# A change to a kernel

A Trainium2 kernel in raw Bass. Each change is traced through the code before it is run; then its result is given, and at the end why.

## The inputs

From the reference program:

~~~python
D_MODEL = 1024
BATCH = 1
SEQ = 512
DEPTH = 2
GRID_W = 64
CTX_LEN = 256
BRANCH = 256
MIX_WIDTH = 4 * BRANCH
CONV_K = 3
ATT_HEADS = 4
ATT_KV_HEADS = 2
HEAD_DIM = 64
ROPE_THETA = 10000.0
Q_BLOCK = 128
HG_HEADS = 4
HG_DK = BRANCH // HG_HEADS
HG_DV = BRANCH // HG_HEADS
HG_CHUNK = 64
FN_GROUPS = 4
FN_DIM = BRANCH // FN_GROUPS
EPS = 1e-6
IN_SPLITS = (256, 256, 256, 256,
             256, 128, 128, 256,
             256, 256, 256, 256, 256,
             256, 256)
IN_COLS = 3584
DEPTH_2 = 1
MEM_LEN = 256
ATTN_HEADS = 8
ATTN_KV_HEADS = 2
ATTN_HEAD_DIM = 64
ATTN_GROUP = ATTN_HEADS // ATTN_KV_HEADS
WINDOW = 128
ATTN_BLOCK = 128
DN_HEADS = 4
DN_HEAD_K = 128
DN_HEAD_V = 128
DN_CONV = 5
DN_CHUNK = 64
N_DIRS = 2
CROSS_HEADS = 4
CROSS_HEAD_DIM = D_MODEL // CROSS_HEADS
D_FF = -(-8 * D_MODEL // (3 * 256)) * 256
ATTN_WIDTH = ATTN_HEADS * ATTN_HEAD_DIM
DN_WIDTH = DN_HEADS * DN_HEAD_V
MIX_WIDTH_2 = ATTN_WIDTH + DN_WIDTH
_drawn_inputs = setup_inputs
def setup_inputs(seed=0):
    out = dict(first_inputs(seed))
    for name, value in second_inputs(seed + 1).items():
        if name != "x":
            out[name + "_2"] = value
    return out
def setup_inputs(seed=0):
    import zlib
    import numpy as np
    out = dict(_drawn_inputs(seed))
    spreads = {}
    factors = {'ctx': 6.41,
     'q_norm_g': 8.0,
     'k_norm_g': 8.0,
     'hgrn_lb': 4.22,
     'hgrn_norm_g': 2.711,
     'g_dn_out_2': 4.08,
     'attn_sink_2': 41.129,
     'g_mix_post_2': 3.407,
     'g_cross_pre_2': 4.478,
     'g_mem_2': 2.889,
     'g_cross_post_2': 12.92,
     'g_ffn_pre_2': 10.842,
     'g_ffn_post_2': 22.671}
    for name, (base, spread) in spreads.items():
        noise = np.random.default_rng([zlib.crc32(name.encode()), seed]).standard_normal(out[name].shape)
        drawn = base * np.exp(spread * noise) if base else spread * noise
        out[name] = __import__('jax').numpy.asarray(drawn.astype(out[name].dtype))
    for name, factor in factors.items():
        out[name] = (out[name] * factor).astype(out[name].dtype)
    return out
~~~

## The kernel

This version passes the check below. Parts that the changes do not touch are left out, as marked.

~~~python
from contextlib import ExitStack
import numpy as np
import concourse.bass as bass
from concourse import mybir
F32 = mybir.dt.float32
F32R = mybir.dt.float32r
I32 = mybir.dt.int32
ALU = mybir.AluOpType
ACT = mybir.ActivationFunctionType
AX = mybir.AxisListType
P = 128
D = 1024
KT = D // P
LAT, CTX = 512, 256
TOK = LAT + CTX
CH = 128
NCH, NLAT = TOK // CH, LAT // CH
EPS = 1e-6
DEPTH = 2
HD = 64
RING = 5
# ... lines 22 to 25 left out
HQ, HZ, FF, FB, HI, AQ, AK, AV, AZ, FU, FZ, CB, CZ, CC, CV = 0, 2, 4, 6, 8, 10, 12, 13, 14, 16, 18, 20, 22, 24, 26
NPROJ = 28
MIX = [CB, CB + 1, AZ, AZ + 1, HZ, HZ + 1, FZ, FZ + 1]
CTX_TILES_LAST = (FF, FF + 1, FB, FB + 1, HI, HI + 1, AK, AV)
N_MOD = 3 * KT
MOD_FIRST = 2 * KT
N_GATE = N_MOD - MOD_FIRST
FOURIER_CHUNKS = {0: NLAT + 1, 1: NLAT}
def chunk_plan():
# ... lines 35 to 41 stand in the diff
    plan["end"] = at
    return plan
PLAN = chunk_plan()
def where(stage, n):
    if stage == "mod1":
        return PLAN["proj0"] + 2 * n
    if stage == "gate0":
        return PLAN["proj0"] + 2 * N_MOD + 3 * (n // 2) + n % 2
    if stage == "proj0":
# ... lines 51 to 57 stand in the diff
        chunks[name], chunk_at[name], tile_at[name] = n, c, t
        c, t = c + n, t + tiles
    return chunks, chunk_at, tile_at
# ... lines 61 to 67 left out
CONST_COLS, N_CONST = table([("ident", P), ("ones", P), ("ones_head", P), ("rot_pair", P), ("cos", LAT), ("sin", LAT),
# ... lines 69 to 71 left out
PAR_COLS, N_PAR = table([("c", 2 * KT), ("norm_g", DEPTH * KT), ("b_mod", DEPTH * N_MOD), ("conv_w", DEPTH * 6),
                         ("q_g", DEPTH), ("k_g", DEPTH), ("lb", 8), ("hg_g", DEPTH * 2), ("final_g", KT),
                         ("g_mix_pre", KT), ("conv2", 60), ("a_log", 8), ("dt_bias", 8), ("g_dn", 1), ("sink", 8),
                         ("g_mix_post", KT), ("g_cross_pre", KT), ("g_mem", KT), ("g_cross_post", KT),
                         ("g_ffn_pre", KT), ("g_ffn_post", KT)])
SPLIT_STREAM = [where(name, n) for name in SPLIT_CHUNKS for n in range(SPLIT_CHUNKS[name])]
# ... lines 78 to 84 stand in the diff
EVAC = evacuation_plan()
N_LAYER0, N_LAYER1, N_MEM, N_FINAL, N_MIX_PRE, N_MIX_POST, N_CROSS_PRE, N_CROSS_POST, N_FFN_PRE, N_FFN_POST = range(10)
# ... lines 87 to 90 left out
def build(nc, tokens, mem, positions, weights, const_d, const2_d, par_d, out):
    with ExitStack() as ctx:
        def sb(name, shape, dt=F32):
            return ctx.enter_context(nc.sbuf_tensor(name, shape, dt))
        def sem(name):
            return ctx.enter_context(nc.semaphore(name))
# ... lines 97 to 106 left out
        with ExitStack() as same_place:
            bufs = {n: same_place.enter_context(nc.sbuf_tensor(n, shape, F32)) for n, shape in shapes.items()}
        rounded_bufs = {n: sb(n + "_r", shape, F32R) for n, shape in shapes.items()}
        xn, proj, ring, const, work, scratch, state, qe_2, conv_tmp = bufs.values()
        def as_r(ap):
            return bass.AP(tensor=rounded_bufs[ap.tensor.name], offset=ap.offset, ap=ap.ap)
# ... lines 113 to 115 left out
        small = sb("small", [P, 520])
        wide_ps = ctx.enter_context(nc.psum_tensor("wide_ps", [P, 2, 1024], F32))
        pair_ps = ctx.enter_context(nc.psum_tensor("pair_ps", [P, 1024], F32))
        duo_ps = ctx.enter_context(nc.psum_tensor("duo_ps", [P, 1024], F32))
        xn_t = xn[:, :].rearrange("p (k t) -> p k t", k=KT)
        cst = {n: const[:, a:b] for n, (a, b) in CONST_COLS.items()}
        prm = {n: par[:, a:b] for n, (a, b) in PAR_COLS.items()}
# ... lines 123 to 146 left out
        chunk_used = sem("chunk_used")
        evacuated = sem("evacuated")
# ... lines 149 to 211 left out
        def mod_row_sb(n):
# ... lines 213 to 215 left out
            return proj[:, CV + 1, at:at + 2 * P] if n < KT + N_MOD // 2 else qe_2[:, at:at + 2 * P]
# ... lines 217 to 221 left out
        ft_bank = lambda s, j: wide_ps[:, j, :] if s else duo_ps[:, 512 * j:512 * j + 512]
        def lead_tile(k):
            return conv_tmp[:, :] if k == 2 else work[:, k, :]
# ... lines 225 to 231 stand in the diff
        spot = [0]
        def place(n):
# ... lines 234 to 239 left out
        cst2 = {n: const2[:, a:b] for n, (a, b) in CONST2_COLS.items()}
        key_c = place(KT * CTX).rearrange("p (k t) -> p k t", k=KT)
        val_c = place(2 * D).rearrange("p (t n) -> p t n", t=2)
# ... lines 243 to 246 left out
        y_2 = xn_t[:, :, 0:LAT]
        pos_i = state_flat[:, 0:LAT].bitcast(I32)
        conv_y = [state_flat[:, 0:LAT], qe_2[:, 0:LAT]]
# ... lines 250 to 254 left out
        def hidden_lead(t):
            return flat[:, (22 + t) * LAT:(23 + t) * LAT] if t < 20 else cst[("cos", "sin")[t - 20]]
        quad = lambda m: wide_ps[:, m // 2 % 2, 512 * (m % 2):512 * (m % 2) + 512]
# ... lines 258 to 264 stand in the diff
        g_soft = g_end
        xn_flat, work_flat = xn[:, :], work[:, :, :].rearrange("p n t -> p (n t)")
# ... lines 267 to 310 left out
        const2_landed, mem_landed, pos_landed = sem("const2_landed"), sem("mem_landed"), sem("pos_landed")
# ... lines 312 to 315 left out
        rp_rot, rp_ready = sem("rp_rot"), sem("rp_ready")
        v2_ps, v2_ready = sem("v2_ps"), sem("v2_ready")
# ... lines 318 to 324 stand in the diff
        dn_y_ps, dn_y, dn_z_ps, dn_t = (sem(n) for n in ("dn_y_ps", "dn_y", "dn_z_ps", "dn_t"))
        dn_p_ps, dn_p, dn_c_ps, dn_c, dn_r = (sem(n) for n in ("dn_p_ps", "dn_p", "dn_c_ps", "dn_c", "dn_r"))
# ... lines 327 to 334 left out
        def _(sp):
            sp.dma_start(par[:, :], par_d).then_inc(par_landed, 16)
            lead = 4 * RING
            for c in range(lead):
                if c >= RING:
                    sp.wait_ge(chunk_used, c - RING + 1)
# ... lines 341 to 347 left out
            with sp.Fori(0, turns) as turn:
                for s in range(RING):
                    sp.wait_ge(chunk_used, turn * RING + (lead - RING + s + 1))
                    sp.dma_start(ring[:, s, :], weights[turn * RING + (lead + s)]).then_inc(landed[s], 16)
            for c in range(lead + turns * RING, PLAN["end"]):
                sp.wait_ge(chunk_used, c - RING + 1)
# ... lines 354 to 358 left out
        def _(pool):
            def link(ins):
                pool_count[0] += 1
                ins.then_inc(pool_chain, 1)
                pool.wait_ge(pool_chain, pool_count[0])
# ... lines 364 to 368 left out
            def split(src, lead, done):
                lead_count[0] += 1
                pool.tensor_copy(as_r(lead), src).then_inc(lead_ready, 1)
                pool.wait_ge(lead_ready, lead_count[0])
                pool.tensor_tensor(as_r(src), src, as_r(lead).bitcast(F32), ALU.subtract).then_inc(done, 1)
            def split_weights(stage, chunks=None):
                for n in chunks or range(SPLIT_CHUNKS[stage]):
                    c, m = where(stage, n), SPLIT_AT[stage] + n
                    pool.wait_ge(w_lead_ready, m + 1)
                    wt = ring[:, c % RING, :]
                    pool.tensor_tensor(as_r(wt), wt, as_r(w_lead[:, m % 2, :]).bitcast(F32), ALU.subtract).then_inc(w_split, 1)
# ... lines 380 to 388 left out
            def conv(ly, j):
                w = width(ly, CB)
                taps = prm["conv_w"].rearrange("p (l t j) -> p l t j", l=DEPTH, t=3)
                cb, cc, cv, cz, tmp = proj[:, CB + j, 0:w], proj[:, CC + j, 0:w], proj[:, CV + j, 0:w], proj[:, CZ + j, 0:w], conv_tmp[:, 0:w]
                pool.wait_ge(evacuated, EVAC[f"proj{ly}"] + NPROJ)
                link(pool.tensor_tensor(cc, cc, cv, ALU.mult))
                link(pool.tensor_scalar(cv, cc, taps[:, ly, 1, j:j + 1], None, ALU.mult))
                for tap, to, frm in ((0, 1, 0), (2, 0, 1)):
                    link(pool.tensor_scalar(tmp, cc, taps[:, ly, tap, j:j + 1], None, ALU.mult))
                    for a, b in pieces(w):
                        n = b - a - 1
                        link(pool.tensor_tensor(cv[:, a + to:a + to + n], cv[:, a + to:a + to + n],
                                                tmp[:, a + frm:a + frm + n], ALU.add))
                link(pool.tensor_tensor(cv, cv, cb, ALU.mult))
                pool.tensor_tensor(cb, cv, cz, ALU.mult).then_inc(conv_out, 1)
                pool.wait_ge(conv_out, 2 * ly + j + 1)
            def key_products(ly, j):
                n, w = 2 * ly + j, width(ly, HQ)
                pool.wait_ge(hg_gate, 4 * ly + 2 * j + 2)
                pool.tensor_tensor(key_sum(j)[:, 0:w], hg_k(j, 0)[:, 0:w], hg_k(j, 1)[:, 0:w], ALU.add).then_inc(hg_sum, 1)
                pool.wait_ge(hg_sum, n + 1)
                pool.tensor_tensor(key_sum(j)[:, 0:w], key_sum(j)[:, 0:w], proj[:, HQ + j, 0:w], ALU.mult).then_inc(hg_qk, 1)
            for ly in range(DEPTH):
                split_weights(f"proj{ly}")
                for j in range(2):
                    key_products(ly, j)
                    conv(ly, j)
                split_mix(ly)
            split_weights("proj_2")
            for n, c in enumerate(DN_CHUNKS):
                q = tile_2[:, DQ2:DQ2 + 4, c * CH:(c + 1) * CH]
                pool.wait_ge(dn_kq_ps, n + 1)
                for d in range(2):
                    if c == chunk_at(d, 0):
# ... lines 423 to 427 left out
            for n, c in enumerate(DN_CHUNKS):
                for d in range(2):
                    pool.wait_ge(dn_x, 2 * n + d + 1)
                    qk = dn_qk(dn_unit(d, chunk_at(d, c)))
                    pool.tensor_tensor(qk, qk, cst2[f"tri{d}"].unsqueeze(1).broadcast_to([P, 4, CH]), ALU.mult).then_inc(dn_qk_ready, 1)
# ... lines 433 to 456 left out
        def _(act):
            act_count = [0]
            def link(ins):
                act_count[0] += 1
                ins.then_inc(act_chain, 1)
                act.wait_ge(act_chain, act_count[0])
            logs_loaded = [False]
            def logs_and_exps():
                if not logs_loaded[0]:
                    act.preload_act_table_set("natural_log_exp_and_others")
                    logs_loaded[0] = True
# ... lines 468 to 470 left out
            def inverse_root(dst, src, scale, done):
                logs_and_exps()
                link(act.activation(dst, src, ACT.Ln, bias=eps[:, 0:1], scale=scale))
                act.activation(dst, dst, ACT.Exp, scale=-0.5).then_inc(done, 1)
# ... lines 475 to 478 left out
            def mean_root(n, w):
# ... lines 480 to 483 left out
                inverse_root(root[:, 0:w], pair_ps[:, 0:w], 1.0 / D, root_ready)
# ... lines 485 to 489 left out
            def modulation_row(n):
                ly, b = MOD_BLOCKS[n]
                act.wait_ge(chunk_used, mod_chunk(ly, 2 * b + 1) + 1)
                if n >= 2:
                    act.wait_ge(mod_turned, n - 1)
# ... lines 495 to 504 stand in the diff
                    c, m = where(stage, i), SPLIT_AT[stage] + i
                    act.wait_ge(landed[c % RING], 16 * (c // RING + 1))
                    if m >= 2:
                        act.wait_ge(chunk_used, SPLIT_STREAM[m - 2] + 1)
                    act.activation(as_r(w_lead[:, m % 2, :]), ring[:, c % RING, :], ACT.Copy).then_inc(w_lead_ready, 1)
            def leads_after(stage, tile, following=None):
                n = SPLIT_CHUNKS[stage]
                step = 3 if stage == "down" else 1
                for i in range(step * tile + 2, step * tile + 2 + step):
                    if i < n:
                        weight_leads(stage, i)
                    elif following:
                        weight_leads(following, i - n)
            def modulate(ly):
                act.wait_ge(mod_ready, (2, 4)[ly])
                for k in range(KT):
                    act.wait_ge(scaled, 8 * ly + k + 1)
                    for s, (a, b) in enumerate(pieces(TOK)):
                        act.activation(xn_t[:, k, a:b], xn_t[:, k, a:b], ACT.Identity, bias=mod[:, ly, k, s:s + 1],
                                       scale=mod_scale[:, ly, k, s:s + 1]).then_inc(xn_ready, 1)
            def lower_bounds():
                act.wait_ge(lb_ready, 1)
                act.activation(lb, lb_e, other(ACT.Sigmoid)).then_inc(lb_ready, 1)
                act.activation(lb_rest, lb_e, other(ACT.Sigmoid), scale=-1.0).then_inc(lb_ready, 1)
            def gates(ly, j, d):
                f, k, one = hg_f(j, d), hg_k(j, d), slice(2 * d + j, 2 * d + j + 1)
                ins = act.activation(f, k, other(ACT.Sigmoid))
                if ly == 0:
                    act.activation(k, k, ACT.Sigmoid, scale=-1.0).then_inc(hg_gate, 1)
# ... lines 534 to 537 left out
                act.activation(k, k, ACT.Copy, scale=lb_rest[:, one]).then_inc(hg_gate, 1)
            def keys_by_token(ly, j, d):
                u = 4 * ly + 2 * j + d
                act.wait_ge(hg_kt_ps, u + 1)
                act.activation(k_tok(d), update_ps(j, d)[:, 0:TOK].rearrange("p (c f) -> p c f", c=NCH), ACT.Copy).then_inc(hg_kt, 1)
# ... lines 543 to 565 left out
            def attention(ly):
                act.wait_ge(vt_ps, 3 * ly + 3)
                act.activation(v_tok[:, 0], pair_ps[:, 0:TOK].rearrange("p (c f) -> p c f", c=NCH), ACT.Copy).then_inc(vt_ready, 1)
                pairs = att_pairs(ly)
                for n in range(len(pairs) + 1):
# ... lines 571 to 573 left out
                    for r in range(2):
                        if n < len(pairs):
# ... lines 576 to 578 left out
                            act.activation(pair_probs(p)[:, r * (b - a):(r + 1) * (b - a)], wide_ps[:, r, a:b], ACT.Exp,
                                           bias=neg_max[:, m % 4:m % 4 + 1], scale=HD ** -0.5,
# ... lines 581 to 583 left out
            def turned_copy(p, q):
# ... lines 585 to 588 left out
                act.activation(pair_probs_t(p)[:, 512 * q:512 * q + 512], turn_bank(g), ACT.Copy).then_inc(at_pt, 1)
            def fourier_step(ly, n):
# ... lines 591 to 595 left out
                act.activation(ft_buf[:, tt, :], pair_ps[:, 512 * (m % 2):512 * (m % 2) + 256], ACT.Copy).then_inc(ft_a, 1)
            def output(ly):
                act.wait_ge(mod_ready, 5)
                for n in range(KT):
# ... lines 600 to 609 left out
                    act.wait_ge(chunk_used, PLAN[f"out{ly}"] + n + 1)
# ... lines 611 to 613 left out
                    for s, (a, b) in enumerate(pieces(w)):
                        ins = act.activation(resid[:, n % 2, a:b], wide_ps[:, g % 2, a:b], ACT.Copy,
                                             scale=mod[:, ly, 2 * KT + n, s:s + 1])
                        if b == w:
                            ins.then_inc(evacuated, 1)
# ... lines 619 to 631 left out
            act.activation(c_wide[:, :, 0:2], prm["c"].rearrange("p (k s) -> p k s", s=2), other(ACT.Silu)).then_inc(c_ready, 1)
            lower_bounds()
            for ly in range(DEPTH):
# ... lines 635 to 652 left out
                for j in range(2):
                    act.wait_ge(vt_ps, 3 * ly + j + 1)
                    act.activation(v_tok[:, j], duo_ps[:, 0:TOK].rearrange("p (c f) -> p c f", c=NCH), ACT.Copy).then_inc(vt_ready, 1)
# ... lines 656 to 670 left out
            act.wait_ge(chunk_used, PLAN["out1"] + KT)
            act.dma_start(const2, const2_d).then_inc(const2_landed, 16)
            act.wait_ge(hg_out, 4)
            act.wait_ge(chunk_used, PLAN["out1"] + KT)
            act.dma_start(pos_i, positions).then_inc(pos_landed, 16)
            def norm_leads(n, tiles=range(KT)):
                for k in tiles:
                    act.wait_ge(scaled, 8 * n + k + 1)
                    act.activation(as_r(lead_tile(k)[:, 0:LAT]), y_2[:, k, :], ACT.Copy).then_inc(norm_lead, 1)
            for n in range(KT):
                evacuate("ck", n, PLAN["ck"] + n + 1, CTX, key_c[:, n, :])
# ... lines 682 to 685 left out
            for n in range(KT):
                g = EVAC["cv"] + n
                act.wait_ge(chunk_used, PLAN["cv"] + n + 1)
                act.activation(val_c[:, :, n * P:(n + 1) * P], wide_ps[:, g % 2, 0:2 * P].rearrange("p (t n) -> p t n", t=2),
                               ACT.Copy).then_inc(evacuated, 1)
                if n == 0:
                    mean_root(N_MIX_PRE, LAT)
# ... lines 693 to 704 stand in the diff
                if 0 <= q < 12:
                    act.wait_ge(cv_sum, q + 1)
# ... lines 707 to 714 left out
                if 0 <= n < 8:
                    act.wait_ge(l2_ss, n + 1)
# ... lines 717 to 733 stand in the diff
                a, b, _, _ = window_keys(WIN[n][1])
                act.wait_ge(w_pt_ps, n + 1)
                if n >= 2:
                    act.wait_ge(w_o_ps, n - 1)
                act.activation(probs_t(n)[:, 0:2 * (b - a)].rearrange("p (r t) -> p r t", r=2), win_turned[:, :, 0:b - a],
                               ACT.Copy).then_inc(w_pt, 1)
            for n in range(len(WIN) + 2):
# ... lines 741 to 746 left out
                for r in range(2):
                    p = probs(n)[:, r * (b - a):(r + 1) * (b - a)]
                    one = slice(2 * (n % 2) + r, 2 * (n % 2) + r + 1)
                    act.activation(p, p, ACT.Exp, bias=neg_max2[:, one], accum_out=row_sum2[:, one]).then_inc(w_exp, 1)
                act.activation(win_stat(sink_e, n), win_stat(sink_e, n), ACT.Exp).then_inc(w_exp, 1)
            logs_and_exps()
            for n, c in enumerate(DN_CHUNKS):
                for d in range(2):
# ... lines 755 to 764 left out
                    if c != chunk_at(d, 0):
                        if d and n >= 2:
                            act.wait_ge(dn_qg, DN_GROWN[n - 2])
                        act.activation(q_grow(0, c) if d == 0 else dn_grow(n), ps, ACT.Exp).then_inc(dn_grown, 1)
                    act.activation(s_decay[:, c, 4 * d:4 * d + 4], ps[:, :, last], ACT.Exp).then_inc(dn_g_used, 1)
                    act.wait_ge(act_chain, done)
                    act.activation(e, e, ACT.Exp, scale=-1.0).then_inc(dn_e_ready, 1)
            for n in range(2):
                act.wait_ge(dn_p_ps, n + 1)
                act.activation(dn_corner(n), dn_bank(6 + n), ACT.Copy, scale=-1.0).then_inc(dn_p, 1)
            for s in range(NLAT):
                for d in range(2):
# ... lines 777 to 782 left out
                    act.activation(dn_vn(d), by_head(dn_bank(2 + d)), ACT.Copy).then_inc(dn_v, 1)
# ... lines 784 to 809 left out
            for m in range(len(CROSS) + 2):
                if m >= 2:
# ... lines 812 to 814 left out
                    act.activation(probs_t(m - 2)[:, 0:CTX], twin(m - 2)[:, 0:CTX], ACT.Copy).then_inc(c_pt, 1)
                if m < len(CROSS):
# ... lines 817 to 820 left out
                    act.activation(probs(m)[:, 0:CTX], quad(m)[:, 0:CTX], ACT.Exp, bias=neg_max2[:, one],
                                   scale=256 ** -0.5, accum_out=row_sum2[:, one]).then_inc(c_exp, 1)
# ... lines 823 to 828 left out
                    evacuate("gu", t, PLAN["gu"] + t + 1, LAT, tile_2[:, t // 2, :], other(ACT.Silu))
# ... lines 830 to 835 left out
        def _(dve):
            dve_count = [0]
            def link(ins):
                dve_count[0] += 1
                ins.then_inc(dve_chain, 1)
                dve.wait_ge(dve_chain, dve_count[0])
            def modulation(ly):
                n = (MOD_FIRST, N_MOD)[ly]
                dve.wait_ge(mod_turned, (KT, len(MOD_BLOCKS))[ly])
                bias = prm["b_mod"][:, ly * N_MOD:ly * N_MOD + n].unsqueeze(2).broadcast_to([P, n, 2])
                dve.tensor_tensor(mod[:, ly, 0:n], mod_ps[ly][:, 0:2 * n].rearrange("p (n s) -> p n s", s=2), bias,
                                  ALU.add).then_inc(mod_ready, 1)
# ... lines 848 to 851 left out
            def first_gates():
                dve.wait_ge(mod_turned, len(MOD_BLOCKS))
                bias = prm["b_mod"][:, MOD_FIRST:N_MOD].unsqueeze(2).broadcast_to([P, N_GATE, 2])
# ... lines 855 to 945 left out
            def attention(ly):
                pairs = att_pairs(ly)
                for n in range(len(pairs) + 3):
# ... lines 949 to 966 left out
                    if n >= 3:
# ... lines 968 to 970 left out
                        dve.tensor_tensor(az, duo_ps[:, 512 * ((p - 3) % 2):512 * ((p - 3) % 2) + CH], az, ALU.mult).then_inc(at_out, 1)
# ... lines 972 to 983 left out
            def residual(ly):
                w = width(ly, HQ)
                for n in range(KT):
                    dve.wait_ge(evacuated, EVAC[f"out{ly}"] + n + 1)
                    dve.tensor_tensor(h[:, n, 0:w], h[:, n, 0:w], resid[:, n % 2, 0:w], ALU.add).then_inc(h_ready, 1)
# ... lines 989 to 1035 left out
            def half_turn():
                dve.memset(half_pi, float(np.pi / 2)).then_inc(rope_arg, 1)
                dve.wait_ge(const2_landed, 16)
# ... lines 1039 to 1050 left out
            def scale_and_split(n, gain):
                for k in range(KT + 2):
# ... lines 1053 to 1055 left out
                    if k >= 2:
                        y, lead = y_2[:, k - 2, :], as_r(lead_tile(k - 2)[:, 0:LAT]).bitcast(F32)
                        dve.wait_ge(norm_lead, NORM_LEADS[n] + k - 1)
                        dve.tensor_tensor(as_r(y), y, lead, ALU.subtract).then_inc(x_split, 1)
# ... lines 1060 to 1062 left out
            taps = prm["conv2"].rearrange("p (n t) -> p n t", t=5)
            def query_key_length(n):
                x, r = tile_2[:, DQ2 + n, :], l2_root[:, n % 2, :]
                dve.wait_ge(l2_rt, n + 1)
                dve.scalar_tensor_tensor(out=x, in0=x, scalar=P ** -0.5 if n < 4 else 1.0, in1=r, op0=ALU.mult,
                                         op1=ALU.mult).then_inc(l2_ready, 1)
            def rope(n):
                x, t = tile_2[:, n, :], work[:, 2, 0:LAT]
                dve.wait_ge(rp_rot, n + 1)
# ... lines 1072 to 1081 stand in the diff
                    dve.wait_ge(cv_ready, q - 1)
                link(dve.tensor_scalar(y, x, taps[:, q, 2:3], None, ALU.mult))
                for t in (0, 1, 3, 4):
                    off = t - 2
                    a, b = max(0, -off), LAT - max(0, off)
                    ins = dve.scalar_tensor_tensor(out=y[:, a:b], in0=x[:, a + off:b + off], scalar=taps[:, q, t:t + 1],
                                                   in1=y[:, a:b], op0=ALU.mult, op1=ALU.add)
                    if t < 4:
                        link(ins)
                    else:
                        ins.then_inc(cv_sum, 1)
# ... lines 1093 to 1112 stand in the diff
                    i, c = WIN[n]
                    a, b, ma, mb = window_keys(c)
# ... lines 1115 to 1117 left out
                    for r in range(2):
                        one = slice(2 * (n % 2) + r, 2 * (n % 2) + r + 1)
                        link(dve.tensor_tensor_reduce(probs(n)[:, r * (b - a):(r + 1) * (b - a)], win_bank(n, r)[:, 0:b - a],
                                                      cst2["window"][:, ma:mb], HD ** -0.5, sinks[:, i, r:r + 1], ALU.add, ALU.max,
                                                      row_max2[:, one]))
                    link(dve.tensor_scalar(win_stat(neg_max2, n), win_stat(row_max2, n), -1.0, None, ALU.mult))
                    dve.tensor_tensor(win_stat(sink_e, n), win_stat(neg_max2, n), sinks[:, i, :], ALU.add).then_inc(w_max, 1)
# ... lines 1125 to 1134 left out
                if n >= 4:
# ... lines 1136 to 1138 left out
                    dve.tensor_copy(tile_2[:, i, c * CH:(c + 1) * CH], duo_ps[:, 512 * (m % 2):512 * (m % 2) + CH]).then_inc(w_out_s, 1)
# ... lines 1140 to 1291 left out
        def _(pe):
            def use_chunk(c):
                pe.wait_ge(landed[c % RING], 16 * (c // RING + 1))
                return ring[:, c % RING, :]
            def project(stage, tile, chunk, k_tiles, rhs, w, rhs_ready=None):
# ... lines 1297 to 1299 left out
                for k in range(k_tiles):
                    if k % KT == 0:
                        wt = use_chunk(chunk + k // KT)
# ... lines 1303 to 1309 left out
            def project_split(stage, tile, k_order, lead, rest, w, input_ready=None):
                g = EVAC[stage] + tile
                if g >= 2:
                    pe.wait_ge(evacuated, g - 1)
                for n, k in enumerate(k_order):
                    if n % KT == 0:
                        at = tile * -(-len(k_order) // KT) + n // KT
                        m = SPLIT_AT[stage] + at
                        pe.wait_ge(w_split, m + 1)
                        w_rest = as_r(ring[:, where(stage, at) % RING, :])
                        w_first = as_r(w_lead[:, m % 2, :])
                    if input_ready:
                        input_ready(n)
                    cols = slice(k % KT * P, (k % KT + 1) * P)
                    for a, b in pieces(w):
                        for p, (wt, x) in enumerate(((w_first, lead(k)), (w_first, rest(k)), (w_rest, lead(k)))):
                            last = pe.matmul(wide_ps[:, g % 2, a:b], wt[:, cols], as_r(x[:, a:b]),
                                             start=n == 0 and p == 0, stop=n == len(k_order) - 1 and p == 2)
                    if n % KT == KT - 1 or n == len(k_order) - 1:
                        last.then_inc(chunk_used, 1)
            def after(before):
                return lambda n: pe.wait_ge(x_split, before + n + 1)
# ... lines 1332 to 1334 left out
            def modulation_part(ly, m):
                b, half = divmod(m, 2)
                wt = use_chunk(mod_chunk(ly, m)).rearrange("p (k n) -> p k n", k=4)
# ... lines 1338 to 1466 left out
            def attention(ly):
# ... lines 1468 to 1472 left out
                for n in range(len(pairs) + 2):
                    p = ATT0[ly] + n
                    if n < len(pairs):
# ... lines 1476 to 1478 left out
                        for a, b in ([(0, LAT)] if c < NLAT else []) + [(LAT, TOK)]:
                            for r in range(2):
                                rows = slice(64 * r, 64 * r + 64)
# ... lines 1482 to 1506 left out
            def fourier(ly):
                chunk = PLAN[f"dft{ly}"]
                m = FT0[ly]
                for s in (0, 1)[:2 - ly]:
                    lo, n_t = ((0, NLAT), (LAT, 2))[s]
                    size = n_t * P
                    chunks = NLAT if s == 0 else 1
                    for j in range(2):
# ... lines 1515 to 1522 left out
                        for tt in range(n_t):
                            at = chunk + (tt if s == 0 else 0)
                            wt = use_chunk(at)
# ... lines 1526 to 1531 left out
                            if j and (s == 0 or tt == n_t - 1):
                                last.then_inc(chunk_used, 1)
# ... lines 1534 to 1552 left out
            for ly in range(DEPTH):
# ... lines 1554 to 1570 left out
                for j in range(2):
                    pe.wait_ge(evacuated, EVAC[f"proj{ly}"] + NPROJ)
# ... lines 1573 to 1629 left out
            def mix2_ready(k):
                if k < 4:
                    pe.wait_ge(mix_split, 14 + k + 1)
                else:
                    pe.wait_ge(x_split, X_SPLITS["out_2"] + k - 3)
            def ck(n):
                project("ck", n, PLAN["ck"] + n, KT, lambda k: mem_x[:, k, :], CTX, scaled_by(N_MEM) if n == 0 else None)
            pe.wait_ge(const2_landed, 16)
            for n in range(KT):
                ck(n)
# ... lines 1640 to 1644 left out
            for n in range(KT):
                g = EVAC["cv"] + n
                pe.wait_ge(evacuated, g - 1)
                wt = use_chunk(PLAN["cv"] + n)
                for t in range(2):
                    for k in range(KT):
# ... lines 1651 to 1658 stand in the diff
                        pe.wait_ge(rp_ready, n - 1)
                    pe.matmul(pair_ps[:, 512 * (n % 2):512 * (n % 2) + LAT], cst2["rot_half"], tile_2[:, n, :], start=True,
                              stop=True).then_inc(rp_rot, 1)
                n = t - 11
                if 0 <= n < 8:
                    pe.wait_ge(l2_sq, n + 1)
                    if n >= 2:
                        pe.wait_ge(l2_rt, n - 1)
                    else:
# ... lines 1668 to 1691 stand in the diff
            pe.wait_ge(v2_ready, 1)
            pe.wait_ge(rp_ready, 5)
            for n in range(len(WIN) + 3):
                if n < len(WIN):
# ... lines 1696 to 1699 left out
                    for r in range(2):
                        rows = slice(64 * r, 64 * r + 64)
                        last = pe.matmul(win_bank(n, r)[:, 0:b - a], tile_2[rows, i, c * CH:(c + 1) * CH], tile_2[rows, AK2, a:b],
# ... lines 1703 to 1735 left out
            pe.wait_ge(gate_step, G_DONE)
            for n, c in enumerate(DN_CHUNKS):
                run = slice(c * CH, (c + 1) * CH)
                wide = lambda v: v.broadcast_to([P, P])
                for d in range(2):
                    if n:
                        pe.wait_ge(dn_g_used, 2 * n + d - 1)
                    four(by_head(dn_bank(d)), lambda hd: wide(g_tok[:, c, 4 * d + hd:4 * d + hd + 1]), lambda hd: cst2[f"tri{d}"]).then_inc(dn_g_ps, 1)
# ... lines 1744 to 1750 left out
                    pe.transpose(by_head(dn_bank(6))[:, hd, :], tile_2[:, DK2 + hd, run], cst["ident"])
                for hd in range(4):
                    last = pe.transpose(by_head(dn_bank(7))[:, hd, :], tile_2[:, DV2 + hd, run], cst["ident"])
# ... lines 1754 to 1858 left out
                project_split("out_2", n, range(KT), mix2_lead, lambda k: tile_2[:, MIX2[k], :], LAT, mix2_ready if n == 0 else None)
# ... lines 1860 to 1864 left out
                project_split("cq", n, range(KT), lead_tile, lambda k: y_2[:, k, :], LAT, after(X_SPLITS["cq"]) if n == 0 else None)
# ... lines 1866 to 1896 left out
                project_split("co", n, range(KT), lead_tile, lambda k: o_c[:, k, :], LAT,
                              (lambda k: pe.wait_ge(mix_split, 18 + k + 1)) if n == 0 else None)
# ... lines 1899 to 1903 left out
                project_split("gu", n, range(KT), lead_tile, lambda k: y_2[:, k, :], LAT, after(X_SPLITS["gu"]) if n == 0 else None)
            for n in range(KT):
                project_split("down", n, range(22), hidden_lead, lambda k: tile_2[:, k, :], LAT,
                              after(X_SPLITS["down"]) if n == 0 else None)
# ... lines 1908 to 1915 left out
def chunks_of(w):
    k, n = w.shape
    return w.reshape(k // P, P, n // P, P).transpose(2, 1, 0, 3).reshape(n // P, P, k)
# ... lines 1919 to 1941 left out
    read, written = (t % (2 * b) >= b, s % (2 * b) < b) if not back else (t % (2 * b) < b, s % (2 * b) >= b)
# ... lines 1943 to 1953 left out
def constants():
    n = HD // 4
    rows, cols = np.divmod(np.arange(LAT), 64)
# ... lines 1957 to 1974 left out
def in_2_order():
    return np.concatenate([head_pairs([h for i in range(4) for h in (i, i + 4)]), np.arange(512, 2816)])
def lay_out(i):
# ... lines 1978 to 1983 left out
    stream = [mods[0][0:MOD_FIRST]]
    for ly in range(DEPTH):
# ... lines 1986 to 1991 left out
        stream += [proj, lat.astype(np.float32)]
        stream += [ctx.astype(np.float32)] if ly == 0 else []
        stream += [chunks_of(a["w_out"][ly][out_rows])]
    w_in_2 = a["w_in_2"][0]
    ab = np.zeros((D, P), np.float32)
    ab[:, 0:16] = w_in_2[:, 2816:2832]
    down = np.zeros((24 * P, D), np.float32)
# ... lines 1999 to 2005 stand in the diff
    assert weights.shape == (PLAN["end"], P, CHUNK)
    wide = lambda v: np.broadcast_to(v.reshape(1, -1), (P, v.size))
    par = {
# ... lines 2009 to 2013 left out
        "conv2": a["conv_w_2"][0].reshape(5, 12, P).transpose(2, 1, 0).reshape(P, 60), "a_log": wide(a["a_log_2"]),
        "dt_bias": wide(a["dt_bias_2"]), "g_dn": a["g_dn_out_2"].T, "sink": wide(a["attn_sink_2"]),
# ... lines 2016 to 2038 left out
~~~

## The check

Each version is built for the chip and then run in the instruction-level simulator with its race detector on. The run must end, and the outputs must be finite and agree with the reference within bounds. A version can fail by a data race, a semaphore race, a deadlock, NaN or inf, wrong values, a read of memory that it has not written, or a refusal by the build. The simulator fills memory that was never written with NaN and refuses most reads of bytes that still belong to an earlier tile.

## Change 1, to the kernel above

~~~diff
--- before.py
+++ after.py
@@ -35,7 +35,7 @@
     at, plan = 0, {}
     for name, n in ([("mod0", MOD_FIRST), ("proj0", NPROJ + N_MOD + N_GATE), ("dft0", FOURIER_CHUNKS[0]), ("out0", KT),
                      ("proj1", NPROJ), ("dft1", FOURIER_CHUNKS[1]), ("out1", KT)]
-                    + [("ck", KT), ("cv", KT), ("proj_2", 22), ("ab_2", 1), ("out_2", KT), ("cq", KT), ("co", KT),
+                    + [("ck", KT), ("cv", KT), ("ab_2", 1), ("proj_2", 22), ("out_2", KT), ("cq", KT), ("co", KT),
                        ("gu", 44), ("down", 3 * KT)]):
         plan[name] = at
         at += n
@@ -51,7 +51,7 @@
         return PLAN["proj0"] + (2 * n + 1 if n < N_MOD else 2 * N_MOD + 3 * (n - N_MOD) + 2)
     return PLAN[stage] + n
 def split_plan():
-    stages = [("proj0", NPROJ, KT), ("out0", KT, KT), ("proj1", NPROJ, KT), ("out1", KT, KT), ("proj_2", 22, KT),
+    stages = [("proj0", NPROJ, KT), ("out0", KT, KT), ("proj1", NPROJ, KT), ("out1", KT, KT), ("ab_2", 1, KT), ("proj_2", 22, KT),
               ("out_2", KT, KT), ("cq", KT, KT), ("co", KT, KT), ("gu", 44, KT), ("down", 3 * KT, 22)]
     chunks, chunk_at, tile_at, c, t = {}, {}, {}, 0, 0
     for name, n, tiles in stages:
@@ -78,7 +78,7 @@
 def evacuation_plan():
     at, plan = 0, {}
     for name, n in [("proj0", NPROJ), ("out0", KT), ("proj1", NPROJ), ("out1", KT), ("ck", KT), ("cv", KT),
-                    ("proj_2", 22), ("ab_2", 1), ("out_2", KT), ("cq", KT), ("co", KT), ("gu", 44), ("down", KT)]:
+                    ("ab_2", 1), ("proj_2", 22), ("out_2", KT), ("cq", KT), ("co", KT), ("gu", 44), ("down", KT)]:
         plan[name] = at
         at += n
     return plan
@@ -225,7 +225,7 @@
         def mix_lead(k):
             return (xn_t[:, 5, :], xn_t[:, 6, :], state_flat, xn_t[:, 0, :], xn_t[:, 7, :], work[:, 5, :],
                     conv_tmp[:, :], qe_2[:, :])[k]
-        X_SPLITS = {"proj0": 0, "out0": KT, "proj1": KT + 1, "out1": 2 * KT + 1, "proj_2": 2 * KT + 2,
+        X_SPLITS = {"proj0": 0, "out0": KT, "proj1": KT + 1, "out1": 2 * KT + 1, "ab_2": 2 * KT + 2,
                     "out_2": 3 * KT + 2, "cq": 3 * KT + 6, "gu": 4 * KT + 6, "down": 5 * KT + 6}
         MIX_ORDER = [0, 1, 4, 5, 6, 7, 2, 3]
         flat = proj[:, :, :].rearrange("p n t -> p (n t)")
@@ -258,7 +258,8 @@
         twin = lambda m: pair_ps[:, 512 * (m % 2):512 * (m % 2) + 512]
         half_pi = small[:, 210:211]
         row_max2, neg_max2, row_sum2, row_inv2, sink_e = (small[:, 212 + 4 * n:216 + 4 * n] for n in range(5))
-        ab = small[:, 240:304].rearrange("p (c n) -> p c n", c=NLAT)
+        ab_rows = qe_2[0:32, 0:LAT]
+        ab = duo_ps[:, 512:640].rearrange("p (c n) -> p c n", c=NLAT)
         g_tok, g_end, beta, g_neg, g_exp, s_decay = (
             small[:, 304 + 32 * n:336 + 32 * n].rearrange("p (c n) -> p c n", c=NLAT) for n in range(6))
         a_exp = small[:, 496:504]
@@ -318,7 +319,8 @@
         w_s, w_max, w_exp, w_p, w_pt_ps, w_pt, w_o_ps, w_out_s = (
             sem(n) for n in ("w_s", "w_max", "w_exp", "w_p", "w_pt_ps", "w_pt", "w_o_ps", "w_out"))
         gate_step = sem("gate_step")
-        G_SUM, G_LOGS, G_DECAY, G_CUM_PS, G_CUM, G_EXP, G_DONE = 1, 4, 5, 6, 8, 9, 10
+        G_TURNED, G_SUM, G_LOGS, G_DECAY, G_CUM_PS, G_CUM, G_EXP, G_DONE = 1, 2, 5, 6, 7, 9, 10, 11
+        GATE_TILE, CUM_TILE, ROPE_TILE = 1, 4, 2
         dn_g_ps, dn_g_used, dn_e_ready, dn_kq_ps, dn_x, dn_tok_ps, dn_tok = (
             sem(n) for n in ("dn_g_ps", "dn_g_used", "dn_e_ready", "dn_kq_ps", "dn_x", "dn_tok_ps", "dn_tok"))
         dn_grown, dn_qg, dn_qk_ready = sem("dn_grown"), sem("dn_qg"), sem("dn_qk_ready")
@@ -495,10 +497,10 @@
                 if n == KT + N_MOD // 2:
                     act.wait_ge(qk_norm, 3)
                 act.activation(mod_row_sb(n), mod_row_ps(ly, b), ACT.Copy).then_inc(mod_row, 1)
-            def evacuate(stage, tile, chunks, w, dst, func=ACT.Copy):
+            def evacuate(stage, tile, chunks, w, dst, func=ACT.Copy, rows=P):
                 g = EVAC[stage] + tile
                 act.wait_ge(chunk_used, chunks)
-                act.activation(dst, wide_ps[:, g % 2, 0:w], func).then_inc(evacuated, 1)
+                act.activation(dst, wide_ps[0:rows, g % 2, 0:w], func).then_inc(evacuated, 1)
                 act.wait_ge(evacuated, g + 1)
             def weight_leads(stage, n, count=1):
                 for i in range(n, n + count):
@@ -693,12 +695,29 @@
                 if n >= 3:
                     norm_leads(N_MIX_PRE, (2 * n - 6, 2 * n - 5) if n < 7 else ())
                 if n == KT - 3:
-                    weight_leads("proj_2", 0, 2)
+                    weight_leads("ab_2", 0)
+                    weight_leads("proj_2", 0)
+            def first_gate_steps():
+                act.wait_ge(gate_step, G_SUM)
+                logs_and_exps()
+                act.activation(beta, ab[:, :, 8:16], ACT.Exp, scale=-1.0).then_inc(gate_step, 1)
+                link(act.activation(g_soft, g_tok, ACT.Abs))
+                link(act.activation(g_soft, g_soft, ACT.Exp, scale=-1.0))
+                act.activation(g_soft, g_soft, ACT.Ln, bias=1.0).then_inc(gate_step, 1)
+                act.activation(a_exp, prm["a_log"], ACT.Exp).then_inc(gate_step, 1)
             act.wait_ge(rope_arg, 2)
             link(act.activation(cos_2, sin_2, ACT.Abs))
             link(act.activation(cos_2, cos_2, other(ACT.Sin), bias=half_pi, scale=-1.0))
             act.activation(sin_2, sin_2, other(ACT.Sin)).then_inc(rope_table, 1)
+            weight_leads("proj_2", 1)
+            evacuate("ab_2", 0, PLAN["ab_2"] + 1, LAT, ab_rows, rows=32)
             for t in range(22):
+                if t == GATE_TILE + 1:
+                    first_gate_steps()
+                if t == CUM_TILE + 1:
+                    act.wait_ge(gate_step, G_CUM)
+                    logs_and_exps()
+                    act.activation(g_exp, g_neg, ACT.Exp, scale=-1.0).then_inc(gate_step, 1)
                 leads_after("proj_2", t)
                 evacuate("proj_2", t, PLAN["proj_2"] + t + 1, LAT, tile_2[:, t, :], ACT.Copy if t < DG2 else other(ACT.Silu))
                 q = t - DQ2 - 2
@@ -717,17 +736,6 @@
                     if n >= 2:
                         act.wait_ge(l2_ready, n - 1)
                     inverse_root(l2_root[:, n % 2, :], pair_ps[:, 512 * (n % 2):512 * (n % 2) + LAT], 1.0, l2_rt)
-            evacuate("ab_2", 0, PLAN["ab_2"] + 1, 64, small[:, 240:304])
-            act.wait_ge(evacuated, EVAC["ab_2"] + 1)
-            act.wait_ge(gate_step, G_SUM)
-            logs_and_exps()
-            act.activation(beta, ab[:, :, 8:16], ACT.Exp, scale=-1.0).then_inc(gate_step, 1)
-            link(act.activation(g_soft, g_tok, ACT.Abs))
-            link(act.activation(g_soft, g_soft, ACT.Exp, scale=-1.0))
-            act.activation(g_soft, g_soft, ACT.Ln, bias=1.0).then_inc(gate_step, 1)
-            act.activation(a_exp, prm["a_log"], ACT.Exp).then_inc(gate_step, 1)
-            act.wait_ge(gate_step, G_CUM)
-            act.activation(g_exp, g_neg, ACT.Exp, scale=-1.0).then_inc(gate_step, 1)
             act.wait_ge(v2_ps, 1)
             act.activation(v_tok[:, 0, 0:NLAT, :], duo_ps[:, 0:LAT].rearrange("p (c f) -> p c f", c=NLAT), ACT.Copy).then_inc(v2_ready, 1)
             def window_transposed(n):
@@ -1072,10 +1080,27 @@
                 link(dve.tensor_tensor(t, pair_ps[:, 512 * (n % 2):512 * (n % 2) + LAT], sin_2, ALU.mult))
                 link(dve.tensor_tensor(x, x, cos_2, ALU.mult))
                 dve.tensor_tensor(x, x, t, ALU.add).then_inc(rp_ready, 1)
+            dve.wait_ge(gate_step, G_TURNED)
+            dve.tensor_tensor(g_tok, ab[:, :, 0:8], prm["dt_bias"].unsqueeze(1).broadcast_to([P, NLAT, 8]), ALU.add).then_inc(gate_step, 1)
             dve.wait_ge(rope_table, 1)
+            for n in range(5):
+                rope(n)
+                if n == 0:
+                    dve.wait_ge(gate_step, G_LOGS)
+                    link(dve.scalar_tensor_tensor(out=g_tok, in0=g_tok, scalar=0.0, in1=g_soft, op0=ALU.max, op1=ALU.add))
+                    dve.scalar_tensor_tensor(out=g_tok, in0=g_tok, scalar=-1.0, in1=a_exp.unsqueeze(1).broadcast_to([P, NLAT, 8]),
+                                             op0=ALU.mult, op1=ALU.mult).then_inc(gate_step, 1)
+                    link(dve.tensor_scalar(beta, beta, 1.0, None, ALU.add))
+                    link(dve.reciprocal(beta, beta))
+                if n == 2:
+                    dve.wait_ge(gate_step, G_CUM_PS)
+                    for d in range(2):
+                        dve.tensor_scalar(g_neg[:, :, 4 * d:4 * d + 4], duo_ps[:, 16 * d:16 * d + 16].rearrange("p (c n) -> p c n", c=NLAT),
+                                          -1.0, None, ALU.mult).then_inc(gate_step, 1)
+                if n == 4:
+                    dve.wait_ge(gate_step, G_EXP)
+                    dve.tensor_scalar(g_exp, g_exp, -1.0, None, ALU.mult).then_inc(gate_step, 1)
             for q in range(12):
-                if q < 5:
-                    rope(q)
                 x, y = tile_2[:, DQ2 + q, :], conv_y[q % 2]
                 dve.wait_ge(evacuated, EVAC["proj_2"] + DQ2 + q + 1)
                 if q >= 2:
@@ -1093,20 +1118,6 @@
                 if q >= 5:
                     query_key_length(q - 5)
             query_key_length(7)
-            dve.wait_ge(evacuated, EVAC["ab_2"] + 1)
-            dve.tensor_tensor(g_tok, ab[:, :, 0:8], prm["dt_bias"].unsqueeze(1).broadcast_to([P, NLAT, 8]), ALU.add).then_inc(gate_step, 1)
-            dve.wait_ge(gate_step, G_LOGS)
-            link(dve.scalar_tensor_tensor(out=g_tok, in0=g_tok, scalar=0.0, in1=g_soft, op0=ALU.max, op1=ALU.add))
-            dve.scalar_tensor_tensor(out=g_tok, in0=g_tok, scalar=-1.0, in1=a_exp.unsqueeze(1).broadcast_to([P, NLAT, 8]),
-                                     op0=ALU.mult, op1=ALU.mult).then_inc(gate_step, 1)
-            link(dve.tensor_scalar(beta, beta, 1.0, None, ALU.add))
-            link(dve.reciprocal(beta, beta))
-            dve.wait_ge(gate_step, G_CUM_PS)
-            for d in range(2):
-                dve.tensor_scalar(g_neg[:, :, 4 * d:4 * d + 4], duo_ps[:, 16 * d:16 * d + 16].rearrange("p (c n) -> p c n", c=NLAT),
-                                  -1.0, None, ALU.mult).then_inc(gate_step, 1)
-            dve.wait_ge(gate_step, G_EXP)
-            dve.tensor_scalar(g_exp, g_exp, -1.0, None, ALU.mult).then_inc(gate_step, 1)
             sinks = prm["sink"].rearrange("p (r i) -> p i r", r=2)
             for n in range(len(WIN) + 4):
                 if n < len(WIN):
@@ -1651,8 +1662,20 @@
                         last = pe.matmul(wide_ps[:, g % 2, t * P:(t + 1) * P], mem_x[:, k, t * P:(t + 1) * P],
                                          wt[:, k * P:(k + 1) * P], start=k == 0, stop=k == KT - 1)
                 last.then_inc(chunk_used, 1)
+            project_split("ab_2", 0, range(KT), lead_tile, lambda k: y_2[:, k, :], LAT, after(X_SPLITS["ab_2"]))
             for t in range(22):
-                n = t - 6
+                if t == GATE_TILE:
+                    pe.wait_ge(evacuated, EVAC["ab_2"] + 1)
+                    for c in range(NLAT):
+                        last = pe.transpose(ab[:, c, :], ab_rows[:, c * CH:(c + 1) * CH], cst["ident"][0:32, 0:32])
+                    last.then_inc(gate_step, 1)
+                if t == CUM_TILE:
+                    pe.wait_ge(gate_step, G_DECAY)
+                    for d in range(2):
+                        last = pe.matmul(duo_ps[:, 16 * d:16 * d + 16], cst2[f"tri{d}"], g_tok[:, :, 4 * d:4 * d + 4], start=True,
+                                         stop=True)
+                    last.then_inc(gate_step, 1)
+                n = t - ROPE_TILE
                 if 0 <= n < 5:
                     pe.wait_ge(evacuated, EVAC["proj_2"] + n + 1)
                     if n >= 2:
@@ -1668,24 +1691,8 @@
                         pe.wait_ge(rp_ready, 5 - n)
                     pe.matmul(pair_ps[:, 512 * (n % 2):512 * (n % 2) + LAT], cst["ones"], l2_square[:, n % 2, :], start=True,
                               stop=True).then_inc(l2_ss, 1)
-                project_split("proj_2", t, range(KT), lead_tile, lambda k: y_2[:, k, :], LAT,
-                              after(X_SPLITS["proj_2"]) if t == 0 else None)
-            wt = use_chunk(PLAN["ab_2"])
-            g = EVAC["ab_2"]
-            pe.wait_ge(evacuated, g - 1)
-            for c in range(NLAT):
-                for k in range(KT):
-                    for p, x in enumerate((as_r(lead_tile(k)).bitcast(F32), as_r(y_2[:, k, :]).bitcast(F32))):
-                        last = pe.matmul(wide_ps[:, g % 2, 16 * c:16 * c + 16], x[:, c * CH:(c + 1) * CH],
-                                         wt[:, k * P:k * P + 16], start=k == 0 and p == 0, stop=k == KT - 1 and p == 1)
-            last.then_inc(chunk_used, 1)
-            pe.wait_ge(gate_step, G_DECAY)
-            pe.wait_ge(const2_landed, 16)
-            for d in range(2):
-                last = pe.matmul(duo_ps[:, 16 * d:16 * d + 16], cst2[f"tri{d}"], g_tok[:, :, 4 * d:4 * d + 4], start=True, stop=True)
-            last.then_inc(gate_step, 1)
+                project_split("proj_2", t, range(KT), lead_tile, lambda k: y_2[:, k, :], LAT)
             pe.wait_ge(l2_rt, 8)
-            pe.wait_ge(gate_step, G_CUM)
             for c in range(NLAT):
                 last = pe.transpose(duo_ps[:, c * CH:(c + 1) * CH], tile_2[:, AV2, c * CH:(c + 1) * CH], cst["ident"])
             last.then_inc(v2_ps, 1)
@@ -1999,7 +2006,7 @@
     down[0:2816] = a["w_down_2"][0]
     ckv = a["w_ckv_2"][0]
     gu = a["w_gate_up_2"][0].reshape(D, 2, 22, P).transpose(0, 2, 1, 3).reshape(D, 44 * P)
-    stream += [chunks_of(ckv[:, 0:D]), chunks_of(ckv[:, D:]), chunks_of(w_in_2[:, in_2_order()]), chunks_of(ab),
+    stream += [chunks_of(ckv[:, 0:D]), chunks_of(ckv[:, D:]), chunks_of(ab), chunks_of(w_in_2[:, in_2_order()]),
                chunks_of(a["w_out_2"][0][dn_rows]), chunks_of(a["w_cq_2"][0]), chunks_of(a["w_co_2"][0]),
                chunks_of(gu), chunks_of_down(down)]
     weights = np.concatenate(stream, 0)
~~~

### Trace

1. Hunks in order.
 - `chunk_plan`, `split_plan`, `evacuation_plan`: "ab_2" moves in front of "proj_2" and becomes a split stage of 1 chunk.
 - `X_SPLITS`: key "proj_2" becomes "ab_2".
 - `ab` moves from SBUF `small` to PSUM `duo_ps[:, 512:640]`. New `ab_rows = qe_2[0:32, 0:LAT]`.
 - `G_*` values gain `G_TURNED`. Tile constants 1, 4, 2 appear.
 - ACT: `evacuate` gains `rows`. Leads for ab_2 are made, and the gate steps move into the tile loop.
 - DVE: gate arithmetic moves among the ropes, and the ropes leave the conv loop.
 - PE: `project_split("ab_2", ...)`, transposes at t=1, cumulative matmuls at t=4, ropes from t=2. The old ab_2 block and one `G_CUM` wait are removed.
 - `lay_out`: `chunks_of(ab)` moves ahead of w_in_2.
 - No hunk touches the Pool block.

2. Stream order. Does the host order match PLAN? `chunks_of(ckv[:, D:]), chunks_of(ab), chunks_of(w_in_2...)` matches cv, ab_2, proj_2. `ab` is [1024, 128], one chunk. `PLAN["end"]` is unchanged. They agree.

3. Gate counts. PE transposes give 1 (TURNED), DVE sum 2 (SUM), ACT beta, Ln and a_exp 3, 4, 5 (LOGS=5), DVE decay 6, PE 7 (CUM_PS), two DVE copies 9 (CUM), ACT exp 10, DVE negate 11 (DONE). All constants match.

4. Could the new gate waits form a cycle?
 - ACT at t=2 waits for SUM=2, which needs PE's t=1 transposes and then DVE. PE at t=1 needs only the ab_2 evacuation, which ACT issues before the loop.
 - PE at t=4 waits for DECAY=6. That needs rope(0), fed by PE at t=2, and LOGS, which ACT issues before evacuating tile 2.
 - ACT at t=5 waits for CUM=9. That needs rope(2), fed by PE's rotation at t=4, issued before tile 4.
 No cycle appears here.

5. PSUM and operands. Each transpose takes [32, 128] with `cst["ident"][0:32, 0:32]` and writes [128, 32] at 32c. Four of them fill 128 columns of duo bank 1. The cumulative matmuls write columns 0 to 31, bank 0. ACT and DVE reads of `ab` are ordered by SUM. The removed `G_CUM` wait before the `AV2` transposes is covered: `l2_rt` 8 comes from ACT after ACT's own `G_CUM` wait. `qe_2` is overwritten by conv only after DVE has passed `G_TURNED`. These hold.

6. Leads for ab_2. Let S = SPLIT_AT["ab_2"]; then SPLIT_AT["proj_2"] = S+1. ACT issues `weight_leads("ab_2", 0)`, bringing `w_lead_ready` to S+1, then proj_2 chunk 0 brings S+2. `weight_leads("proj_2", 1)` has m = S+2 and waits for `chunk_used` of SPLIT_STREAM[S], the ab_2 chunk. That needs PE to finish ab_2.

7. Who subtracts the lead from the ab_2 chunk? PE's `project_split` waits `pe.wait_ge(w_split, m + 1)` with m = S and reads `w_rest = as_r(ring[:, ...])`. The increment comes from Pool's `split_weights`. Pool's printed order after the layer loop is `split_weights("proj_2")`, then `for n, c in enumerate(DN_CHUNKS)`. No call for "ab_2" stands there, and the diff adds none. Some layer-phase Pool lines (`split_mix`) are left out, but they are unchanged and ran when "ab_2" was not a split stage.

8. Counts by hand. Before this point `w_split` = S.
 - Pool n=0 of proj_2: m = S+1, waits `w_lead_ready` >= S+2, met by step 6. It subtracts on proj_2's chunk 0 and raises `w_split` to S+1.
 - PE ab_2 waits for S+1 and passes, though its own ring slot still holds the full weights. The sum becomes w_first·lead + w_first·rest + w·lead, about twice the right product. The beta and decay logits are wrong but finite.
 - PE tile 0 of proj_2 (m = S+1) waits for S+2. Pool n=1 needs `w_lead_ready` S+3, which ACT gives after ab_2 is used. It passes, on the signal of chunk 1.
 - Middle, tile 10: waits for S+12, given by Pool n=11. Its lead has m = S+12 and waits for the use of tile 9's chunk, so it is available. It passes.

9. Last trip, tile 21: m = S+22, PE waits for `w_split` >= S+23. Pool's 22 trips end at S+22. Pool then waits `pool.wait_ge(dn_kq_ps, n + 1)` with n=0. That semaphore belongs to the delta phase, whose PE products are issued after the 22 tiles, `v2_ps`, the window loop and `gate_step` DONE. PE cannot reach it. Out_2's splits come later in Pool's program, so nothing else can raise `w_split`. ACT sits in `evacuate("proj_2", 21, ...)` waiting for `chunk_used`. PE and Pool wait on each other for ever.

10. Does a race come first from the shift by one? PE's tile t starts after Pool's split of chunk t+1, which follows chunk t's split in Pool's own increments. `w_lead` slots are reused only after `chunk_used`. The ab_2 ring slot is read by PE after ACT's `landed` wait, through `w_lead_ready` and Pool's `w_split`. The shift only delays PE, so no unordered pair shows.

11. Weighing. The ab_2 values are wrong early, but they surface only in outputs that are compared after the run ends. The run never ends, since the missing Pool split leaves `w_split` one short at tile 21 on every schedule. The forecast is a hang, with wrong values second.

Verdict before the run: it deadlocks (chance of passing: 3 in 100).

### Result

The version read memory that it had not written, or went out of bounds.

~~~text
RuntimeError: Attempt to read data for sbuf tensor ring_r (id: 18) accessed memory that's potentially conflicting with
  - ring (line 108, 
~~~

## Trying a fix

Step 7 found it: Pool never splits the ab_2 chunk, so PE's `w_rest` reads through `ring_r` (id: 18) bytes last written through `ring`, the conflict in the message, which is cut after "line 108". This read precedes step 9's hang. Pool needs the missing call.

~~~diff
--- before.py
+++ after.py
@@ -417,4 +417,5 @@
                     conv(ly, j)
                 split_mix(ly)
+            split_weights("ab_2")
             split_weights("proj_2")
             for n, c in enumerate(DN_CHUNKS):
~~~

Pool now waits for `w_lead_ready` S+1, writes the rounded remainder into the ab_2 slot and raises `w_split` to S+1; the 22 tiles then end at S+23, which tile 21 wants. Pool's added wait is met by ACT during cv, so no cycle appears. The remaining risk is a fault hidden behind the first read: the earlier ropes, `qe_2` as `ab_rows`, or PSUM reuse in left-out lines. Chance of passing: 83 in 100.

The patched version failed with a data race.

~~~text
RaceCondition: Single-core race (core 0)
WRITE(work) without proper synchronization with prior op READ(work) which is DVE instruction #688, but this WRITE is only synchronized with DVE instructions through #687.
Prior Instruction I-4525 : DVE TensorTensor wait:S[dve_chain]>=238 out=[dt.float32@proj_set+512:[[21504, 128], [1, 512]]] in=[dt.float32@proj_set+512:[[21504, 128], [1, 512]], dt.float32@work_set+1536:[[6144, 128], [1, 512]]] op=AluOpType.add  update:S[rp_ready]++1
Current Instruction I-4527 : DVE TensorTensor wait:S[rp_rot]>=3 out=[dt.float32@work_set+1536:[[6144, 128], [1, 512]]] in=[dt.float32@pair_ps_set:[[1024, 128], [1, 512]], dt.float32@proj_set+17409:[[21504, 128], [1, 512]]] op=AluOpType.mult  update:S[dve_chain]++1
~~~

### A second try, on top of the first

The first fault is gone: `ring_r` no longer appears, and a race it hid shows. Prior I-4525 is `rope(1)`'s closing add, which reads `t = work[:, 2, 0:LAT]` (offset 1536) and raises only `rp_ready`. Current I-4527, behind `rp_rot` >= 3, is `rope(2)`'s product, overwriting `t`. PE's third rotation waits only for `rp_ready` >= 1, `rope(0)`, so DVE #688 stays uncovered. The old loop ran a convolution between ropes, whose `link` waits covered the add; taking `rope(q)` out of it set this off. `rope(3)` and `rope(4)` have the same gap: the `g_neg` copies only raise `gate_step`. Each rope must complete before the next writes `t`, so the wait belongs inside `rope`, covering every pair.

~~~diff
--- before.py
+++ after.py
@@ -1082,4 +1082,5 @@
                 link(dve.tensor_tensor(x, x, cos_2, ALU.mult))
                 dve.tensor_tensor(x, x, t, ALU.add).then_inc(rp_ready, 1)
+                dve.wait_ge(rp_ready, n + 1)
             dve.wait_ge(gate_step, G_TURNED)
             dve.tensor_tensor(g_tok, ab[:, :, 0:8], prm["dt_bias"].unsqueeze(1).broadcast_to([P, NLAT, 8]), ALU.add).then_inc(gate_step, 1)
~~~

After rope n the printed increments of `rp_ready` total n+1, all from DVE itself, so the wait is met without another engine and adds no cycle. It orders every read of `t` before the next write, and each later increment after the earlier ones. The convolutions that follow alternate buffers and wait for `cv_ready` from the third on. The remaining risk is a further hidden race or wrong gate values past this point. Chance of passing: 80 in 100.

The patched version passed the check.

The last run confirms both repairs together: Pool's call for "ab_2" supplies the missing remainder and count, and the wait in `rope` closes the race. It does not test either hunk alone, and the patched version was not run on a chip. The patch cures both faults and keeps the change. The waits after `rope(0)` and `rope(4)` add order that the race did not need: linked gate steps already follow `rope(0)`, and no rope follows `rope(4)`.

## Why change 1 failed

By the check, most reads through one tensor of bytes last written through another that shares their place are refused; before the change "ab_2" was read through `ring` and needed no Pool split.

By the race detector, a compute write to a scratch buffer reused from one repeat to the next, such as `t` in `rope`, has to follow a wait or an explicit drain that covers its last read, even on one engine, as the second run shows.

A chip would be harmed by the first fault too (not run): the third product uses whole weights, and `w_split` stops one short of tile 21's wait.

The trace in hindsight. Step 7 found the missing Pool call, and the arithmetic of steps 8 and 9 recounts correctly. Step 8 is right that the wait passes and that the slot still holds the full weights, but it went wrong at "wrong but finite": it treated the read as merely numerically wrong and never asked whether anyone had written the slot under the name `ring_r`. The printed `as_r` returns a view of `rounded_bufs[...]`, a separate tensor over the same bytes. Step 11 then ranked the hang and wrong values without that refusal, which PE meets before tile 0 of proj_2.

Step 1 noted that the ropes leave the conv loop, but no step asked what had ordered one rope's last read of `work[:, 2, 0:LAT]` before the next rope's write. Step 4 followed the ropes for a cycle only, and step 10 considered only the shift by one. The second run showed this race once the first fault was gone, and the patched version closes it with a wait inside `rope`.

To carry over. When a stage is switched to a split path, check that each engine in the chain (lead, subtraction, matmul) has a call for that stage. Where a wait passes on another chunk's increment, ask who wrote the slot under the alias being read before counting ahead to a hang. When work is moved out of a loop, ask which waits between its repeats had covered a shared buffer.
